# A change to a kernel

A Trainium2 kernel in Tile. Each change is traced through the code before it is run; then its result is given, and at the end why.

## The reference

~~~python
import numpy as np
def setup_inputs():
    batch, seq, hidden, n_experts, expert_hidden = 16, 512, 512, 8, 2048
    return {
        "x": np.random.randn(batch, seq, hidden).astype(np.float32),
        "router_logits": np.random.randn(batch, seq, n_experts).astype(np.float32),
        "expert_weights": np.random.randn(n_experts, hidden, expert_hidden).astype(np.float32),
    }
def reference(x: np.ndarray, router_logits: np.ndarray,
              expert_weights: np.ndarray) -> np.ndarray:
    logits_max = np.max(router_logits, axis=-1, keepdims=True)
    probs = np.exp(router_logits - logits_max)
    probs = probs / np.sum(probs, axis=-1, keepdims=True)
    batch, seq, hidden = x.shape
    n_experts = expert_weights.shape[0]
    expert_hidden = expert_weights.shape[2]
    output = np.zeros((batch, seq, expert_hidden), dtype=np.float32)
    for e in range(n_experts):
        expert_out = np.matmul(x, expert_weights[e])
        output += probs[:, :, e:e+1] * expert_out
    return output.astype(np.float32)
import numpy as _np_drawn
_drawn = setup_inputs
def setup_inputs():
    _np_drawn.random.seed(117245765)
    return _drawn()
~~~

## The kernel

This version passes the check below.

~~~python
from contextlib import ExitStack, contextmanager
from itertools import count
import concourse.bass as bass
import concourse.tile as tile
from concourse import bass_utils, mybir
from concourse.bass import ds, ts
from concourse._compat import with_exitstack
@with_exitstack
def kernel_body(
    ctx: ExitStack,
    tc: tile.TileContext,
    x: bass.AP,
    router_logits: bass.AP,
    expert_weights: bass.AP,
    out: bass.AP,
):
    nc = tc.nc
    P = 128
    f16 = mybir.dt.float16
    f32 = mybir.dt.float32
    ADD, SUB, MUL = mybir.AluOpType.add, mybir.AluOpType.subtract, mybir.AluOpType.mult
    AX = mybir.AxisListType.X
    B, S, H = x.shape
    E, _, EH = expert_weights.shape
    T = B * S
    C = H // P
    HE = E // 2
    NB = 512
    NH = EH // 2
    WARM = 13
    HQ = 256
    NHQ = T // HQ
    NI = NHQ // 2
    assert E == 8 and C == 4 and NH == 2 * NB
    x_f = x.flatten_outer_dims()
    out_f = out.flatten_outer_dims()
    dram = ctx.enter_context(tc.tile_pool(name="dram", bufs=1, space=bass.MemoryType.DRAM))
    wpool = ctx.enter_context(tc.tile_pool(name="wpool", bufs=15))
    zpool = ctx.enter_context(tc.tile_pool(name="zpool", bufs=10))
    xpool = ctx.enter_context(tc.tile_pool(name="xpool", bufs=8))
    hpool = ctx.enter_context(tc.tile_pool(name="hpool", bufs=1))
    cpool = ctx.enter_context(tc.tile_pool(name="cpool", bufs=1))
    K8 = 2 * C
    BLOCKS = ((0, 0), (1, 0), (0, 1), (1, 1))
    used = {i: -1 for i in range(15)}
    places = {}
    turn = count()
    def share(**sizes):
        order = sorted(used, key=used.get)
        for use, n in sizes.items():
            places[use], order = [order[:n], 0], order[n:]
    def h_tile(shape, dtype, use="any"):
        mine, i = places[use]
        places[use][1] = (i + 1) % len(mine)
        used[mine[i]] = next(turn)
        return hpool.tile(shape, dtype, name="h", tag=f"h{mine[i]}")
    share(any=15)
    tiny = cpool.tile([P, 1], f32, name="tiny")
    nc.vector.memset(tiny, 0.0)
    nc.scalar.activation(out=tiny, in_=tiny, func=mybir.ActivationFunctionType.Exp)
    with tc.tile_pool(name="psum0", bufs=1, space=bass.MemoryType.PSUM) as psum0:
        zero = h_tile([P, NB], f16)
        nc.vector.memset(zero, 0.0)
        every = psum0.tile([P, 8, NB], f32, name="every")
        for i in range(WARM):
            nc.tensor.matmul(every[:, i % 8, :], zero[:, 0:P], zero, start=True, stop=True)
    psum = ctx.enter_context(tc.tile_pool(name="psum", bufs=8, space=bass.MemoryType.PSUM))
    last = {}
    pinned = [True]
    def note(i):
        last[i.ins.engine] = i.ins
    def dve(i):
        note(i)
        if pinned[0]:
            tc.keep_in_program_order(i)
    def tt(o, a, b, op):
        dve(nc.vector.tensor_tensor(out=o, in0=a, in1=b, op=op))
    @contextmanager
    def behind():
        with ExitStack() as stack:
            for i in list(last.values()):
                stack.enter_context(tc.issue_after(i))
            yield
    def sp(o, i):
        note(nc.sync.dma_start(out=o, in_=i))
    def pool(o, i):
        note(nc.gpsimd.dma_start(out=o, in_=i))
    def bank():
        return psum.tile([P, NB], f32, name="ps", tag="ps")
    def mm(ps, z, w, start, stop):
        nc.tensor.matmul(ps, z, w, start=start, stop=stop, skip_group_check=True)
    stored = {}
    def new_w():
        return wpool.tile([P, K8, NB], f16, name="w", tag="w")
    def cast_w(q, kn, e, t):
        k, n = kn
        pool(t[:, ds(e * C, C), :],
             expert_weights[(q // 10 - 1) * HE + 2 * k + e, :,
                            ds((q % 10 - 1) * NH + n * NB, NB)].rearrange("(c p) n -> p c n", p=P))
    def load(what, kn, gate=True):
        t = new_w()
        if gate:
            dve(nc.vector.memset(t.rearrange("p (e c) n -> p e c n", e=2)[:, :, 0, 0:2], 0.0))
        if (what, kn) in stored:
            pool(t, stored[what, kn])
        else:
            for e in range(2):
                cast_w(what, kn, e, t)
        return t
    def store(what, kn, t):
        stored[what, kn] = d = dram.tile([P, K8, NB], f16, name=f"wd{what}_{kn[0]}{kn[1]}")
        sp(d, t)
    def inner_weights(b, t3=None):
        t1 = new_w()
        tt(t1, b[0, 1], b[0, 0], SUB)
        yield
        t2 = new_w()
        tt(t2, b[1, 1], t1, SUB)
        t4 = new_w()
        tt(t4, t2, b[1, 0], SUB)
        yield
        t3 = t3 or b[0, 1]
        tt(t3, b[1, 1], b[0, 1], SUB)
        return {1: b[0, 0], 2: b[1, 0], 3: b[1, 1], 4: t4, 5: t1, 6: t2, 7: t3}
    def softmax(lg, J):
        mx = h_tile([P, J], f32)
        dve(nc.vector.tensor_reduce(out=mx, in_=lg, axis=AX, op=mybir.AluOpType.max))
        tt(lg, lg, mx.unsqueeze(2).to_broadcast([P, J, E]), SUB)
        nc.scalar.activation(out=lg, in_=lg, func=mybir.ActivationFunctionType.Exp)
        sm = h_tile([P, J], f32)
        dve(nc.vector.tensor_reduce(out=sm, in_=lg, axis=AX, op=ADD))
        dve(nc.vector.reciprocal(out=sm, in_=sm))
        pf = h_tile([P, E, J], f32)
        tt(pf, lg.rearrange("p j e -> p e j"), sm.unsqueeze(1).to_broadcast([P, E, J]), MUL)
        return pf
    lg_f = router_logits.flatten_outer_dims()
    P2, P1, PQ = 0, HE, 2 * HE
    xs0 = new_w()
    def cast_x(j):
        pool(xs0[:, ds(j, 2), :], x_f[ds(early[j], 2 * P), :].rearrange("(j p) h -> p j h", p=P))
    early = [2 * HQ * (j // 2) + P * (j % 2) for j in range(8)]
    lg0 = []
    for t in range(2):
        lg0.append(cpool.tile([P, 4, E], f32, name=f"lg0_{t}"))
        for j in range(0, 4, 2):
            sp(lg0[t][:, ds(j, 2)], lg_f[ds(early[4 * t + j], 2 * P), :].rearrange("(j p) e -> p j e", p=P))
    cast_x(0)
    cast_x(2)
    ident = cpool.tile([P, P], f16, name="ident")
    nc.vector.memset(ident, 1.0)
    nc.gpsimd.affine_select(out=ident, in_=ident, compare_op=mybir.AluOpType.is_equal, fill=0.0, base=0,
                            pattern=[[-1, P]], channel_multiplier=1)
    b11 = {kn: new_w() for kn in BLOCKS}
    with behind():
        for kn in BLOCKS[:3]:
            for e in range(2):
                cast_w(11, kn, e, b11[kn])
    cast_x(4)
    cast_x(6)
    for e in range(2):
        cast_w(11, BLOCKS[3], e, b11[BLOCKS[3]])
    def early_p(t):
        pf = softmax(lg0[t], 4)
        ph = cpool.tile([P, HE, 4], f16, name=f"ph0_{t}")
        dve(nc.vector.tensor_copy(ph, pf[:, 0:HE]))
        return ph
    def diag(p):
        d = h_tile([P, 4, P], f16)
        tt(d, ident.unsqueeze(1).to_broadcast([P, 4, P]), p.to_broadcast([P, 4, P]), MUL)
        return d
    def evacuate(o, ps, i):
        if i % 2:
            note(nc.scalar.copy(o, ps))
        else:
            dve(nc.vector.tensor_copy(o, ps))
    z0 = [zpool.tile([P, HE, C, P], f16, name="z", tag="z") for j in range(4)]
    ph0 = [early_p(0)]
    def diag_e(e):
        return diag(ph0[0][:, e].unsqueeze(2))
    def early_z0(e, d):
        for j in range(4):
            ps = bank()
            for c in range(C):
                mm(ps[:, ds(c * P, P)], xs0[:, j, ds(c * P, P)], d[:, j], c == 0, c == C - 1)
            evacuate(z0[j][:, e], ps.rearrange("p (c t) -> p c t", c=C), j)
    z1 = [[zpool.tile([P, 2, C, HQ], f16, name="z", tag="z") for k in range(2)] for t in range(2)]
    def diag_j(j):
        return diag(ph0[1][:, :, ds(j % 4, 1)])
    def early_z1(j, d):
        for k in range(2):
            for c in range(0, C, 2):
                ps = bank()
                for i in range(2):
                    mm(ps[:, ds(i * 2 * P, 2 * P)], xs0[:, j, ds((c + i) * P, P)],
                       d[:, ds(2 * k, 2)].rearrange("p e t -> p (e t)"), i == 0, i == 1)
                evacuate(z1[j // 2 - 2][k][:, :, ds(c, 2), ds(j % 2 * P, P)],
                         ps.rearrange("p (c e t) -> p e c t", c=2, e=2), c // 2)
    R = 4
    J = HQ // R
    p_dram = dram.tile([NHQ, 3 * HE, HQ], f16, name="p_dram")
    lg_v = lg_f.rearrange("(h r j) e -> r h j e", r=R, j=J)
    lg_all = h_tile([P, J, E], f32)
    for r in range(R):
        sp(lg_all[ds(r * NHQ, NHQ)], lg_v[r])
    def softmax_of_all():
        pf = softmax(lg_all, J)
        ph = h_tile([P, 3 * HE, J], f16)
        nc.scalar.copy(ph[:, 0:HE], pf[:, HE:E])
        nc.scalar.copy(ph[:, HE:2 * HE], pf[:, 0:HE])
        tt(ph[:, 2 * HE:], pf[:, 0:HE], pf[:, HE:E], ADD)
        for r in range(R):
            sp(p_dram[:, :, ds(r * J, J)], ph[ds(r * NHQ, NHQ)])
    x_dram = {}
    x_new = []
    def load_x(h):
        xT = xpool.tile([P, C, HQ], f16, name="xT", tag="x")
        if h in x_dram:
            sp(xT, x_dram[h])
        else:
            xs = h_tile([P, HQ // P, H], f16, "xs")
            pool(xs, x_f[ds(h * HQ, HQ), :].rearrange("(j p) h -> p j h", p=P))
            for j in range(HQ // P):
                note(nc.sync.dma_start_transpose(out=xT[:, :, ds(j * P, P)], in_=xs[:, j, :]))
            x_new.append((h, xT))
        return xT
    def store_x():
        while x_new:
            h, xT = x_new.pop()
            x_dram[h] = dram.tile([P, C, HQ], f16, name=f"x_{h}")
            sp(x_dram[h], xT)
    def load_p(h, first):
        pT = xpool.tile([P, HE, HQ], f16, name="pT", tag="x")
        sp(pT, p_dram[h, ds(first, HE), :].partition_broadcast(P))
        return pT
    def mul(xT, pT, e0, ne, t0, nt):
        z = zpool.tile([P, ne, C, nt], f16, name="z", tag="z")
        tt(z, xT[:, :, ds(t0, nt)].unsqueeze(1).to_broadcast([P, ne, C, nt]),
           pT[:, ds(e0, ne), ds(t0, nt)].unsqueeze(2).to_broadcast([P, ne, C, nt]), MUL)
        return z.rearrange("p e c t -> p (e c) t")
    kept = {r: [dram.tile([2, HQ, NB], f32, name=f"kept{r}_{i}") for i in range(NI)] for r in (1, 2, 5)}
    def half(use="any"):
        return h_tile([P, NB], f32, use)
    def out_rows(i, odd, u, cols, n):
        return out_f[ds((2 * i + odd) * HQ + u * P, P), ds(cols * NH + n * NB, NB)]
    def to_kept(r, i, u, n, t):
        if r == 4:
            sp(out_rows(i, 1, u, 0, n), t)
        else:
            sp(kept[r][i][n, ds(u * P, P), :], t)
    def from_kept(r, i, u, n, use):
        t = half(use)
        sp(t, kept[r][i][n, ds(u * P, P), :])
        return t
    def sub_product(r, odd, first, w, prep, start=0, zs=None):
        for d in range(start, NI // 2):
            if zs:
                (a11, a12), (a21, a22) = zs
                zs = None
            else:
                hs = [4 * d + odd, 4 * d + 2 + odd]
                xp = [(load_x(h), load_p(h, first)) for h in hs]
                a11, a12 = (mul(*xp[0], e0, 2, 0, HQ) for e0 in (0, 2))
                a21, a22 = (mul(*xp[1], e0, 2, 0, HQ) for e0 in (0, 2))
            def new(a, b, op):
                z = zpool.tile([P, K8, HQ], f16, name="z", tag="z")
                tt(z, a, b, op)
                return z
            s1 = new(a21, a22, ADD)
            s2 = new(s1, a11, SUB)
            s4 = new(a12, s2, SUB)
            tt(a21, a11, a21, SUB)
            z = {1: a11, 2: a12, 3: s4, 4: a22, 5: s1, 6: s2, 7: a21}
            for u in range(HQ // P):
                banks = {}
                def prod(p, b, start=True):
                    if start:
                        banks[b] = bank()
                    for k in range(K8):
                        mm(banks[b], z[p][:, k, ds(u * P, P)], w[p][:, k, :], start and k == 0, k == K8 - 1)
                    return banks[b]
                def keep(ps):
                    t = half("r")
                    nc.scalar.copy(t, ps)
                    return t
                def put(t, n, a, b, op):
                    o = half("o")
                    tt(o, a, b, op)
                    to_kept(r, 2 * d + t, u, n, o)
                r1 = keep(prod(1, "x"))
                put(0, 0, prod(2, "b"), r1, ADD)
                r5 = keep(prod(5, "q"))
                r2 = keep(prod(6, "x", False))
                put(0, 1, prod(3, "q", False), r2, ADD)
                prod(7, "x", False)
                r3 = keep(banks["x"])
                put(1, 1, banks["x"], r5, ADD)
                put(1, 0, r3, prod(4, "d"), SUB)
            with behind():
                store_x()
                next(prep, None)
        for _ in prep:
            pass
    ready = {}
    def finish(g):
        try:
            while True:
                next(g)
        except StopIteration as e:
            return e.value
    ds_ = [diag_e(0), diag_e(1)]
    early_z0(0, ds_[0])
    for n in range(2):
        ps = [bank() for _ in range(4)]
        for e in range(HE):
            if n == 0 and e < HE - 1:
                if e < 2:
                    ds_.append(diag_e(e + 2))
                early_z0(e + 1, ds_[e + 1])
            for j in range(4):
                for c in range(C):
                    mm(ps[j], z0[j][:, e, c], b11[e // 2, n][:, e % 2 * C + c, :],
                       e + c == 0, e == HE - 1 and c == C - 1)
        if n == 0:
            ph0.append(early_p(1))
            ds_ = [diag_j(j) for j in range(4, 6)]
            softmax_of_all()
        for j in range(4):
            o = half()
            nc.scalar.copy(o, ps[j])
            to_kept(1, j // 2, j % 2, n, o)
        for i in range(2):
            early_z1(4 + 2 * n + i, ds_[i])
        if n == 0:
            ds_ = [diag_j(j) for j in range(6, 8)]
            with behind():
                w = finish(inner_weights(b11, new_w()))
    def weights_of_t1():
        b = {}
        for i, kn in enumerate(BLOCKS):
            b[kn] = load(12, kn)
            yield
            tt(b[kn], b[kn], b11[kn], SUB)
            store("t1", kn, b[kn])
        yield
        ready[5] = yield from inner_weights(b)
    pinned[0] = False
    share(xs=3, r=4, o=8)
    sub_product(1, 0, P1, w, weights_of_t1(), 1,
                [[z.rearrange("p e c t -> p (e c) t") for z in zz] for zz in z1])
    def weights_of_21():
        b = {}
        yield
        for kn in BLOCKS:
            b[kn] = load(21, kn)
            yield
            store(21, kn, b[kn])
        yield
        ready[2] = yield from inner_weights(b)
    sub_product(5, 1, PQ, ready[5], weights_of_21())
    def weights_of_t4():
        b = {}
        for i, kn in enumerate(BLOCKS):
            t, t2 = load(22, kn), load("t1", kn)
            if i < 3:
                b[kn] = load(21, kn)
            yield
            tt(t2, t, t2, SUB)
            store(22, kn, t)
            store("t2", kn, t2)
            if i == 3:
                b[kn] = load(21, kn)
                yield
            tt(b[kn], b[kn], t2, SUB)
        yield
        ready[4] = yield from inner_weights(b)
    share(xs=3, r=4, o=8)
    sub_product(2, 0, P2, ready[2], weights_of_t4())
    w6, w7, w3 = {}, {}, {}
    def weights_of_main():
        for kn in BLOCKS:
            t, w7[kn] = load(22, kn), load(12, kn)
            yield
            tt(w7[kn], t, w7[kn], SUB)
        for kn in BLOCKS:
            w6[kn] = load("t2", kn)
        yield
        w3.update({kn: load(22, kn, False) for kn in BLOCKS})
    share(r=4, o=11)
    sub_product(4, 1, P2, ready[4], weights_of_main())
    share(m=5, v=4, u=4, r=2)
    QUARTERS = ((0, 0), (0, 1), (1, 1), (1, 0))
    class Rows:
        def __init__(self, q):
            self.q = q
            self.xa, self.p1a = load_x(2 * q), load_p(2 * q, P1)
            self.xb, self.pqb = load_x(2 * q + 1), load_p(2 * q + 1, PQ)
            self.p1b, self.p2a = load_p(2 * q + 1, P1), load_p(2 * q, P2)
            self.z = {r: [None] * 2 for r in (1, 6, 7, 3)}
            self.m1, self.m5 = {}, {}
        def times(self, r, k, x, p):
            z = zpool.tile([P, 2, C, HQ], f16, name="z", tag="z")
            self.z[r][k] = z.rearrange("p e c t -> p (e c) t")
            tt(z, x.unsqueeze(1).to_broadcast([P, 2, C, HQ]),
               p[:, ds(2 * k, 2)].unsqueeze(2).to_broadcast([P, 2, C, HQ]), MUL)
        def less(self, r, k, a, b):
            tt(self.z[r][k], self.z[a][k], self.z[b][k], SUB)
        def a11(self, k):
            self.times(1, k, self.xa, self.p1a)
        def s2(self, k):
            self.times(6, k, self.xb, self.pqb)
            self.less(6, k, 6, 1)
        def s3(self, k):
            self.times(7, k, self.xb, self.p1b)
            self.less(7, k, 1, 7)
        def s4(self, k):
            self.times(3, k, self.xa, self.p2a)
            self.less(3, k, 3, 6)
        def inner(self):
            def part(r, k, t):
                return self.z[r][k][:, :, ds(t * P, P)]
            (a11, a12), (a21, a22) = [[part(3, k, t) for k in range(2)] for t in range(2)]
            s1, s2, s4, s3 = (part(1, k, t) for k in range(2) for t in range(2))
            tt(s1, a21, a22, ADD)
            tt(s2, s1, a11, SUB)
            tt(s4, a12, s2, SUB)
            tt(s3, a11, a21, SUB)
            return {1: a11, 2: a12, 3: s4, 4: a22, 5: s1, 6: s2, 7: s3}
        def load_kept(self, j):
            tn = QUARTERS[j]
            self.m1[tn] = from_kept(1, self.q, *tn, "m")
            self.m5[tn] = from_kept(5, self.q, *tn, "v")
        def c11(self, j):
            tn = QUARTERS[j]
            m2 = from_kept(2, self.q, *tn, "m")
            tt(m2, self.m1[tn], m2, ADD)
            self.put(0, 0, tn, m2)
        def put(self, odd, cols, tn, o, **how):
            nc.gpsimd.dma_start(out=out_rows(self.q, odd, tn[0], cols, tn[1]), in_=o, **how)
    rows = Rows(0)
    for make in (rows.a11, rows.s2, rows.s3):
        for k in range(2):
            make(k)
    for j in range(2):
        rows.load_kept(j)
        rows.c11(j)
    pinned[0] = True
    o10 = None
    sums = inner_weights(w3)
    for q in range(NI):
        following = Rows(q + 1) if q + 1 < NI else None
        def ahead(make, k, following=following):
            if following:
                getattr(following, make)(k)
        def plain(ps, r, w, tn, start):
            t, n = tn
            for k in range(2 * K8):
                mm(ps, rows.z[r][k // K8][:, k % K8, ds(t * P, P)], w[k // K8, n][:, k % K8, :],
                   start, k == 2 * K8 - 1)
        xs, vs = [], []
        if o10:
            o10()
        for j, tn in enumerate(QUARTERS):
            if j > 1:
                rows.load_kept(j)
                rows.c11(j)
            if j < 2:
                rows.s4(j)
            else:
                ahead("a11", j - 2)
            x = bank()
            nc.scalar.copy(x, rows.m1[tn])
            plain(x, 6, w6, tn, False)
            v = half("u")
            tt(v, x, rows.m5[tn], ADD)
            xs.append(x)
            vs.append(v)
        if q == 1:
            inner3 = finish(sums)
        if q:
            z3 = rows.inner()
        for j, tn in enumerate(QUARTERS):
            x, m5 = xs[j], rows.m5[tn]
            plain(x, 7, w7, tn, False)
            c21 = half("m")
            nc.scalar.copy(c21, x)
            rows.put(1, 0, tn, c21, accum_op=ADD)
            tt(m5, x, m5, ADD)
            rows.put(1, 1, tn, m5)
            if j < 2:
                ahead("s2", j)
        def early(j):
            if following:
                following.load_kept(j)
                following.c11(j)
        ahead("s3", 0)
        if q == 0:
            for j, tn in enumerate(QUARTERS):
                y = bank()
                nc.scalar.copy(y, vs[j])
                plain(y, 3, w3, tn, False)
                nc.scalar.copy(vs[j], y)
                rows.put(0, 1, tn, vs[j])
                if j < 2:
                    early(j)
                    next(sums)
            ahead("s3", 1)
            rows = following
            continue
        banks = {}
        def prod(p, b, seed=None, scale=1.0):
            if b not in banks:
                banks[b] = bank()
                if seed is not None:
                    nc.scalar.mul(banks[b], seed, scale)
            for k in range(K8):
                mm(banks[b], z3[p][:, k, :], inner3[p][:, k, :],
                   p in (1, 5) and k == 0, k == K8 - 1)
            return banks[b]
        def put(j, *args, rows=rows, vs=vs):
            tt(vs[j], *args)
            rows.put(0, 1, QUARTERS[j], vs[j])
        v00, v01, v11, v10 = vs
        x = prod(1, "x")
        r1 = half("r")
        nc.scalar.copy(r1, x)
        put(0, prod(2, "b", v00), r1, ADD)
        early(0)
        r5 = prod(5, "q")
        tt(v11, r5, v11, ADD)
        prod(6, "x")
        tt(v01, x, v01, ADD)
        early(1)
        put(1, prod(3, "q"), v01, ADD)
        prod(7, "x")
        r3 = half("r")
        nc.scalar.copy(r3, x)
        put(2, x, v11, ADD)
        ahead("s3", 1)
        d = prod(4, "d", v10, -1.0)
        def o10(put=put, r3=r3, d=d):
            put(3, r3, d, SUB)
        rows = following
    o10()
_INS = ['x', 'router_logits', 'expert_weights']
_OUTS = [((16, 512, 2048), 'float32')]
def kernel(**inputs):
    import numpy as _np
    import concourse.bacc as _bacc
    import concourse.tile as _tile
    from concourse import mybir as _mybir
    from concourse.bass_utils import run_bass_kernel_spmd as _run
    nc = _bacc.Bacc("TRN2", target_bir_lowering=False, num_devices=1)
    arrays, args = {}, []
    for name in _INS:
        a = _np.ascontiguousarray(inputs[name])
        if a.dtype.kind in "iu":
            a = a.astype(_np.int64)
        arrays[f"in_{name}_dram"] = a
        args.append(nc.dram_tensor(f"in_{name}_dram", a.shape, _mybir.dt.from_np(a.dtype), kind="ExternalInput").ap())
    for i, (shape, dtype) in enumerate(_OUTS):
        dt = _mybir.dt.from_np(_np.dtype(dtype))
        args.append(nc.dram_tensor(f"out_{i}_dram", shape, dt, kind="ExternalOutput").ap())
    with _tile.TileContext(nc) as tc:
        kernel_body(tc, *args)
    r = _run(nc, [arrays], core_ids=[0])
    got = tuple(r.results[0][f"out_{i}_dram"] for i in range(len(_OUTS)))
    return got[0]
~~~

## The check

Each version is built for the chip and then run in the instruction-level simulator with its race detector on. The run must end, and the outputs must be finite and agree with the reference within bounds. A version can fail by a data race, a semaphore race, a deadlock, NaN or inf, wrong values, a read of memory that it has not written, or a refusal by the build. The simulator fills memory that was never written with NaN and refuses most reads of bytes that still belong to an earlier tile. Tile gives a tile its slot at its first write; tiles of one tag take their slots in the order in which the code first writes them, while other ready work may be reordered; a deadlock over slots is found when the kernel is built.

## Change 1, to the kernel above

~~~diff
--- before.py
+++ after.py
@@ -73,6 +73,7 @@
         note(i)
         if pinned[0]:
             tc.keep_in_program_order(i)
+    act = dve
     def tt(o, a, b, op):
         dve(nc.vector.tensor_tensor(out=o, in0=a, in1=b, op=op))
     @contextmanager
@@ -92,11 +93,12 @@
     stored = {}
     def new_w():
         return wpool.tile([P, K8, NB], f16, name="w", tag="w")
-    def cast_w(q, kn, e, t):
+    def cast_w(q, kn, e, t, parts=1):
         k, n = kn
-        pool(t[:, ds(e * C, C), :],
-             expert_weights[(q // 10 - 1) * HE + 2 * k + e, :,
-                            ds((q % 10 - 1) * NH + n * NB, NB)].rearrange("(c p) n -> p c n", p=P))
+        for c in range(0, C, C // parts):
+            pool(t[:, ds(e * C + c, C // parts), :],
+                 expert_weights[(q // 10 - 1) * HE + 2 * k + e, ds(c * P, C * P // parts),
+                                ds((q % 10 - 1) * NH + n * NB, NB)].rearrange("(c p) n -> p c n", p=P))
     def load(what, kn, gate=True):
         t = new_w()
         if gate:
@@ -110,18 +112,24 @@
     def store(what, kn, t):
         stored[what, kn] = d = dram.tile([P, K8, NB], f16, name=f"wd{what}_{kn[0]}{kn[1]}")
         sp(d, t)
-    def inner_weights(b, t3=None):
-        t1 = new_w()
-        tt(t1, b[0, 1], b[0, 0], SUB)
-        yield
-        t2 = new_w()
-        tt(t2, b[1, 1], t1, SUB)
-        t4 = new_w()
-        tt(t4, t2, b[1, 0], SUB)
-        yield
+    def inner_sums(b, t3=None):
         t3 = t3 or b[0, 1]
-        tt(t3, b[1, 1], b[0, 1], SUB)
-        return {1: b[0, 0], 2: b[1, 0], 3: b[1, 1], 4: t4, 5: t1, 6: t2, 7: t3}
+        w = {1: b[0, 0], 2: b[1, 0], 3: b[1, 1], 7: t3}
+        def step(p, x, y):
+            if p not in w:
+                w[p] = new_w()
+            tt(w[p], x, y, SUB)
+        return w, [lambda: step(5, b[0, 1], b[0, 0]), lambda: step(6, b[1, 1], w[5]),
+                   lambda: step(4, w[6], b[1, 0]), lambda: step(7, b[1, 1], b[0, 1])]
+    def inner_weights(b):
+        w, sums = inner_sums(b)
+        sums[0]()
+        yield
+        sums[1]()
+        sums[2]()
+        yield
+        sums[3]()
+        return w
     def softmax(lg, J):
         mx = h_tile([P, J], f32)
         dve(nc.vector.tensor_reduce(out=mx, in_=lg, axis=AX, op=mybir.AluOpType.max))
@@ -154,7 +162,7 @@
     with behind():
         for kn in BLOCKS[:3]:
             for e in range(2):
-                cast_w(11, kn, e, b11[kn])
+                cast_w(11, kn, e, b11[kn], 2 if kn == (0, 0) and e == 0 else 1)
     cast_x(4)
     cast_x(6)
     for e in range(2):
@@ -170,7 +178,7 @@
         return d
     def evacuate(o, ps, i):
         if i % 2:
-            note(nc.scalar.copy(o, ps))
+            act(nc.scalar.copy(o, ps))
         else:
             dve(nc.vector.tensor_copy(o, ps))
     z0 = [zpool.tile([P, HE, C, P], f16, name="z", tag="z") for j in range(4)]
@@ -186,15 +194,14 @@
     z1 = [[zpool.tile([P, 2, C, HQ], f16, name="z", tag="z") for k in range(2)] for t in range(2)]
     def diag_j(j):
         return diag(ph0[1][:, :, ds(j % 4, 1)])
-    def early_z1(j, d):
-        for k in range(2):
-            for c in range(0, C, 2):
-                ps = bank()
-                for i in range(2):
-                    mm(ps[:, ds(i * 2 * P, 2 * P)], xs0[:, j, ds((c + i) * P, P)],
-                       d[:, ds(2 * k, 2)].rearrange("p e t -> p (e t)"), i == 0, i == 1)
-                evacuate(z1[j // 2 - 2][k][:, :, ds(c, 2), ds(j % 2 * P, P)],
-                         ps.rearrange("p (c e t) -> p e c t", c=2, e=2), c // 2)
+    def early_z1(j, k, d):
+        for c in range(0, C, 2):
+            ps = bank()
+            for i in range(2):
+                mm(ps[:, ds(i * 2 * P, 2 * P)], xs0[:, j, ds((c + i) * P, P)],
+                   d[:, ds(2 * k, 2)].rearrange("p e t -> p (e t)"), i == 0, i == 1)
+            evacuate(z1[j // 2 - 2][k][:, :, ds(c, 2), ds(j % 2 * P, P)],
+                     ps.rearrange("p (c e t) -> p e c t", c=2, e=2), c // 2)
     R = 4
     J = HQ // R
     p_dram = dram.tile([NHQ, 3 * HE, HQ], f16, name="p_dram")
@@ -251,7 +258,7 @@
         t = half(use)
         sp(t, kept[r][i][n, ds(u * P, P), :])
         return t
-    def sub_product(r, odd, first, w, prep, start=0, zs=None):
+    def sub_product(r, odd, first, w, prep, start=0, zs=None, rest=()):
         for d in range(start, NI // 2):
             if zs:
                 (a11, a12), (a21, a22) = zs
@@ -269,6 +276,9 @@
             s2 = new(s1, a11, SUB)
             s4 = new(a12, s2, SUB)
             tt(a21, a11, a21, SUB)
+            for make in rest:
+                make()
+            rest = ()
             z = {1: a11, 2: a12, 3: s4, 4: a22, 5: s1, 6: s2, 7: a21}
             for u in range(HQ // P):
                 banks = {}
@@ -316,24 +326,26 @@
                 if e < 2:
                     ds_.append(diag_e(e + 2))
                 early_z0(e + 1, ds_[e + 1])
-            for j in range(4):
-                for c in range(C):
+            for c in range(C):
+                for j in range(4):
                     mm(ps[j], z0[j][:, e, c], b11[e // 2, n][:, e % 2 * C + c, :],
                        e + c == 0, e == HE - 1 and c == C - 1)
+            if n == 1:
+                for j, k in pieces[(0, 2, 5, 8)[e]:(2, 5, 8, 8)[e]]:
+                    early_z1(j, k, ds_[j - 4])
+                if e == 1:
+                    sums[0]()
+        for j in range(4):
+            o = half()
+            act(nc.scalar.copy(o, ps[j]))
+            to_kept(1, j // 2, j % 2, n, o)
         if n == 0:
             ph0.append(early_p(1))
-            ds_ = [diag_j(j) for j in range(4, 6)]
             softmax_of_all()
-        for j in range(4):
-            o = half()
-            nc.scalar.copy(o, ps[j])
-            to_kept(1, j // 2, j % 2, n, o)
-        for i in range(2):
-            early_z1(4 + 2 * n + i, ds_[i])
-        if n == 0:
-            ds_ = [diag_j(j) for j in range(6, 8)]
-            with behind():
-                w = finish(inner_weights(b11, new_w()))
+            ds_ = [diag_j(j) for j in range(4, 8)]
+            pieces = [(j, k) for j in range(4, 8) for k in range(2)]
+            w, sums = inner_sums(b11, new_w())
+    sums[1]()
     def weights_of_t1():
         b = {}
         for i, kn in enumerate(BLOCKS):
@@ -346,7 +358,7 @@
     pinned[0] = False
     share(xs=3, r=4, o=8)
     sub_product(1, 0, P1, w, weights_of_t1(), 1,
-                [[z.rearrange("p e c t -> p (e c) t") for z in zz] for zz in z1])
+                [[z.rearrange("p e c t -> p (e c) t") for z in zz] for zz in z1], (sums[3], sums[2]))
     def weights_of_21():
         b = {}
         yield
@@ -435,7 +447,8 @@
             tt(m2, self.m1[tn], m2, ADD)
             self.put(0, 0, tn, m2)
         def put(self, odd, cols, tn, o, **how):
-            nc.gpsimd.dma_start(out=out_rows(self.q, odd, tn[0], cols, tn[1]), in_=o, **how)
+            queue = nc.sync if self.q == NI - 1 and not how else nc.gpsimd
+            queue.dma_start(out=out_rows(self.q, odd, tn[0], cols, tn[1]), in_=o, **how)
     rows = Rows(0)
     for make in (rows.a11, rows.s2, rows.s3):
         for k in range(2):
@@ -462,13 +475,14 @@
         for j, tn in enumerate(QUARTERS):
             if j > 1:
                 rows.load_kept(j)
+            if j > 1 or q == 1:
                 rows.c11(j)
             if j < 2:
                 rows.s4(j)
             else:
                 ahead("a11", j - 2)
             x = bank()
-            nc.scalar.copy(x, rows.m1[tn])
+            act(nc.scalar.copy(x, rows.m1[tn]))
             plain(x, 6, w6, tn, False)
             v = half("u")
             tt(v, x, rows.m5[tn], ADD)
@@ -482,7 +496,7 @@
             x, m5 = xs[j], rows.m5[tn]
             plain(x, 7, w7, tn, False)
             c21 = half("m")
-            nc.scalar.copy(c21, x)
+            act(nc.scalar.copy(c21, x))
             rows.put(1, 0, tn, c21, accum_op=ADD)
             tt(m5, x, m5, ADD)
             rows.put(1, 1, tn, m5)
@@ -491,14 +505,15 @@
         def early(j):
             if following:
                 following.load_kept(j)
-                following.c11(j)
+                if q:
+                    following.c11(j)
         ahead("s3", 0)
         if q == 0:
             for j, tn in enumerate(QUARTERS):
                 y = bank()
-                nc.scalar.copy(y, vs[j])
+                act(nc.scalar.copy(y, vs[j]))
                 plain(y, 3, w3, tn, False)
-                nc.scalar.copy(vs[j], y)
+                act(nc.scalar.copy(vs[j], y))
                 rows.put(0, 1, tn, vs[j])
                 if j < 2:
                     early(j)
@@ -511,7 +526,7 @@
             if b not in banks:
                 banks[b] = bank()
                 if seed is not None:
-                    nc.scalar.mul(banks[b], seed, scale)
+                    act(nc.scalar.mul(banks[b], seed, scale))
             for k in range(K8):
                 mm(banks[b], z3[p][:, k, :], inner3[p][:, k, :],
                    p in (1, 5) and k == 0, k == K8 - 1)
@@ -522,7 +537,7 @@
         v00, v01, v11, v10 = vs
         x = prod(1, "x")
         r1 = half("r")
-        nc.scalar.copy(r1, x)
+        act(nc.scalar.copy(r1, x))
         put(0, prod(2, "b", v00), r1, ADD)
         early(0)
         r5 = prod(5, "q")
@@ -533,7 +548,7 @@
         put(1, prod(3, "q"), v01, ADD)
         prod(7, "x")
         r3 = half("r")
-        nc.scalar.copy(r3, x)
+        act(nc.scalar.copy(r3, x))
         put(2, x, v11, ADD)
         ahead("s3", 1)
         d = prod(4, "d", v10, -1.0)
~~~

### Trace

1. The diff, hunk by hunk.
   - `act = dve` adds `note` and, while pinned, `keep_in_program_order` to ScalarE copies.
   - `cast_w` gains `parts`; `inner_sums` splits the four weight subtractions into steps (tag `w`).
   - The first expert of block (0, 0) is cast in two DMAs.
   - `evacuate` uses `act`; `early_z1` takes one k per call (tag `ps`).
   - `sub_product` gains `rest`, run before its products.
   - The early phase loops c outside j, puts `early_z1` pieces and `sums[0]` inside n == 1, and moves the halves ahead of `early_p(1)` and `softmax_of_all` (tags `h*`).
   - The last `Rows` sends plain puts through `nc.sync`.
   - The c11 of row set 1, j = 0 and 1, moves from q = 0 into q = 1 (`m` slots).
   - The remaining main-loop ScalarE operations are pinned.

2. `cast_w`, parts=2, C=4: c takes 0 and 2. Each DMA writes `t[:, ds(c, 2), :]` from rows `ds(c*128, 256)`, rearranged to [128, 2, 512]. With parts=1, c takes only 0, covering 4 chunks and 512 rows. All bytes are covered once. The fp32 to fp16 cast stays on GpSimd, where the Trainium skill's DMA page places casting DMAs. Closed.

3. Does each step of `inner_sums` have its operands? `w` starts with keys 1, 2, 3 and 7. Step 5 makes w[5] = b01 - b00; step 6 reads w[5]; step 4 reads w[6]; step 7 writes t3. For b11, t3 is a separate `new_w()`, so b11[0, 1] survives for `weights_of_t1`. Calls come as `sums[0]` at n = 1, e = 1, `sums[1]` after the loop, then `rest` = (`sums[3]`, `sums[2]`), after w[6] exists. Products look up `w[4]` and `w[7]` in that same dict after `rest` ran. The lambdas hold their own `w`, so the later `sums = inner_weights(w3)` does not disturb them. In `inner_weights`, step 7 overwrites b01 only after step 5 read it, and w3 is evaluated lazily at the first `next`, after it was filled. Each name is bound and written before use.

4. Slots of `w`, 15 in all: xs0 (1), b11 (4), then first writes 5, 6, 7, 4 make 9; four loads of block 12 make 13; the inner t1, t2, t4 make 16. The sixteenth needs one release. xs0 was last read by `early_z1` in n = 1, well before, so it supplies the slot without depending on anything later. No cycle.

5. The n = 1 interleave. `pieces` holds 8 entries; slices [0:2], [2:5], [5:8], [8:8] take all of them once. `ds_` has four diagonals and `ds_[j - 4]` runs 0 to 3. `ps` holds four accumulators while each piece opens two banks, so at most 4 of the other banks cycle. Do the c-outer loops break accumulation? Each `ps[j]` is its own bank and gets its start flag at e + c == 0 once, stop at e = 3, c = 3. Opening a piece clears bits only in its own bank, which fits the Trainium skill's PSUM zero region of one bank by the quadrants written. In a piece, the matmul of i = 1 lacks start but its columns had their bits cleared by i = 0, so it overwrites. Values stand.

6. Slots of `h`, one buffer per tag, 15 tags. Order: zero 0; mx, sm, pf 1 to 3; lg_all 4; diag_e 5 to 8; halves of n = 0 9 to 12; `early_p(1)` 13, 14, 0; `softmax_of_all` mx 1, sm 2, pf 3, ph 4; diag_j 5 to 8; halves of n = 1 9 to 12. Does ph on tag 4 collide with lg_all? lg_all is last read by the `tt` that makes pf, and ph reads pf, so lg_all's last reader precedes ph's first write. Diagonals 5 to 8 replace diag_e tiles whose matmuls came before or in n = 0. Every tile is at most 2048 bytes, so tags do not grow. Next share: xs 13, 14, 0; r 1 to 4; o 5 to 12; each has earlier readers only.

7. `z` slots: z0 four, z1 four, 8 of 10. s1 and s2 take 10, s4 waits for a z0, last read by the n = 1 matmuls. That wait points backwards in the code, so it closes.

8. The `m` slots, five, with c11 moved. Row 0: m1 0, m2 1, m1 2, m2 3. q = 0: j = 2 takes 4, 0; j = 3 takes 1, 2; c21 takes 3, 4, 0, 1; `early` loads m1 into 2 and 3 with no c11. q = 1: c11 of j = 0 takes 4, j = 1 takes 0; j = 2 takes 1, 2; j = 3 takes 3, 4. Tag 2 at j = 2 held m1 of j = 0, read by its c11 and by the seed copy, both earlier; tag 3 at j = 3 held m1 of j = 1, likewise. c21 takes 0 to 3, then `early` takes 4, 0, 1, 2 with c11 again. q = 2: j = 2 takes 3, 4 (m1 of j = 0, already copied), j = 3 takes 0, 1 (1 being m1 of j = 1). No slot waits on a later reader. Each quarter's c11 runs exactly once: up front plus j > 1 for q = 0, in the loop for q = 1, by `early` plus j > 1 for q from 2 to 15.

9. Can pinned ScalarE operations close a cycle? In q ≥ 1 the code order is four seed copies, four c21 copies, r1, the seed of b, r3, the seed of d. Each waits on matmuls, DVE results or DMAs written earlier in the code. PSUM: four xs banks plus x, b, q, d is 8; d is read by `o10` before the next seed copy. The first writes of `ps` follow that same order. At q = 0, four y banks join four xs banks, and each y seed needs `vs[j]`, made earlier. In the early phase, the pinned halves of n = 0 need only n = 0 matmuls; the unpinned Exp of `early_p(1)` stands on no later operation. Program order satisfies every wait.

10. The sync puts of q = 15. Only puts without `how` move, so the accumulating one stays on GpSimd as the Trainium skill requires. The moved puts are fp32 to fp32, to output rectangles disjoint from the accumulated one (odd rows, column half 0). The r4 data reaches that rectangle by an earlier, tracked write. No new overlap.

11. `act` makes `last` note more ScalarE instructions, but those are earlier ones, giving no forward edges. The `behind()` removed around the weights ordered issue only; data dependencies remain tracked by Tile.

12. The riskiest new access is the reuse of `m` tags after delaying c11; step 8 closes it, since `rows.c11(j)` and the seed copy both precede the reuse two quarters later. No fault was found; the forecast is a pass, with the remaining doubt in the scheduler's handling of the added pins.

Verdict before the run: it passes the check (chance of passing: 88 in 100).

### Result

The version passed the check.

## Why change 1 passed

A near version deadlocked:

~~~text
DeadlockException: Deadlock detected!
Tile h_1142 (needed by I-1143, InstDMACopy from kernel.py::88) is waiting for a slot of tag 'h14' of pool 'hpool' (bufs=1); all of that tag's slots are held by h_749.
Tile h_1149 (needed by I-1150, InstDMACopy from kernel.py::88) is waiting for a slot of tag 'h0' of pool 'hpool' (bufs=1); all of that tag's slots are held by h_942.
Tile h_399 (needed by I-400, InstTensorTensor from kernel.py::78) is waiting for a slot of tag 'h4' of pool 'hpool' (bufs=1); all of that tag's slots are held by h_145.
[cut]
~~~

From that version to this one:

~~~diff
--- before.py
+++ after.py
@@ -342,6 +342,6 @@
         if n == 0:
             ph0.append(early_p(1))
+            softmax_of_all()
             ds_ = [diag_j(j) for j in range(4, 8)]
-            softmax_of_all()
             pieces = [(j, k) for j in range(4, 8) for k in range(2)]
             w, sums = inner_sums(b11, new_w())
~~~

The riskiest place is the rotation of the fifteen `h` tags, each with `bufs=1`. While `share(any=15)` holds, tiles take tags in code order: `zero` h0, `early_p(0)` h1 to h3, `lg_all` h4, the four `diag_e` h5 to h8, the halves of `n == 0` h9 to h12, `early_p(1)` h13, h14, h0. Here `softmax_of_all()` comes next and takes h1 to h4. Its `ph` lands on `lg_all`'s tag, but `ph` is made from `pf` alone, and the `tt` that makes `pf` is the last reader of `lg_all`. The four `diag_j` then take h5 to h8, whose `diag_e` matmuls lie behind.

The near version builds `diag_j` first, so those take h1 to h4. The fourth `tt` needs h4 while `lg_all` still awaits its readers in `softmax_of_all()`. Those come later in the code; all but the `Exp` run on VectorE, and `tc.keep_in_program_order(i)` holds them behind that `tt`: a cycle. The message's `h_399`, an InstTensorTensor waiting for `h4` held by `h_145`, is this pair by the count, since `lg_all` and the fourth diagonal are the first two tiles of `h4`; the two InstDMACopy waits are likely consequences. The deciding rule, slot at first write plus pinned order, comes from the checker's terms and the code. The build stopped, so nothing reached a chip.

The trace in hindsight. The forecast was right. Step 6 decided it: it counted the tags with `softmax_of_all` on 1 to 4 and "diag_j 5 to 8", asked whether `ph` collides with `lg_all`, and closed it by the `tt` that makes `pf`. Recounting confirms its tags and the 2048-byte maximum, the sixteen `w` tiles of step 4, the `m` rotation of step 8 and the eight banks of step 9. Step 12 named the `m` tags as the riskiest access; the near run shows that h4 in step 6 was at least as tight. The pass settles step 12's doubt about the added pins for this build only.

To carry over. When tiles share single-buffer tags in rotation and their writers are pinned in program order, recount the rotation after any reordering, and check that each tag's previous tile has its last reader earlier in that pinned order than the new tile's first write.
